# A change to a kernel

A Trainium2 kernel in Tile for eight cores. Each change is traced through the code before it is run; then its result is given, and at the end why.

## The inputs

From the reference program:

~~~python
D_MODEL = 1024
BATCH = 1
SEQ = 1024
DEPTH = 2
N_MIXERS = 2
N_LRU_LAYERS = (DEPTH + 1) // 2
N_SB_LAYERS = DEPTH // 2
LRU_HEADS = max(4, D_MODEL // 64)
LRU_BLOCK = max(16, (((4 * D_MODEL) // 3) // LRU_HEADS) // 16 * 16)
LRU_WIDTH = LRU_HEADS * LRU_BLOCK
LRU_C = 8.0
CONV_WIDTH = 4
SB_HEAD_DIM = 64
SB_HEADS = max(4, D_MODEL // SB_HEAD_DIM)
SB_WIDTH = SB_HEADS * SB_HEAD_DIM
Q_BLOCK = 128
RMS_EPS = 1e-6
kernel_name = "hybrid_rglru_stickbreaking_trunk"
_drawn_inputs = setup_float32
def setup_float32(seed: int = 0) -> dict:
    key = jax.random.key(0)
    ks = jax.random.split(key, 12)
    f32 = jnp.float32
    x = jax.random.normal(ks[0], (BATCH, SEQ, D_MODEL), f32)
    norm_g = 1.0 + 0.02 * jax.random.normal(ks[1], (DEPTH, D_MODEL), f32)
    final_norm_g = 1.0 + 0.02 * jax.random.normal(ks[2], (D_MODEL,), f32)
    lru_w_in = jax.random.normal(ks[3], (N_LRU_LAYERS, D_MODEL, 2 * LRU_WIDTH), f32) * D_MODEL ** -0.5
    lru_conv_w = jax.random.normal(ks[4], (N_LRU_LAYERS, CONV_WIDTH, LRU_WIDTH), f32) * CONV_WIDTH ** -0.5
    lru_conv_b = 0.01 * jax.random.normal(ks[5], (N_LRU_LAYERS, LRU_WIDTH), f32)
    lru_w_gates = jax.random.normal(ks[6], (N_LRU_LAYERS, LRU_HEADS, LRU_BLOCK, 2 * LRU_BLOCK), f32) * LRU_BLOCK ** -0.5
    lru_b_gates = 0.01 * jax.random.normal(ks[7], (N_LRU_LAYERS, LRU_HEADS, 2 * LRU_BLOCK), f32)
    u = jax.random.uniform(ks[8], (N_LRU_LAYERS, LRU_WIDTH), f32, minval=0.9, maxval=0.999)
    a0 = u ** (1.0 / LRU_C)
    lru_lambda = jnp.log(a0) - jnp.log1p(-a0)
    lru_w_out = jax.random.normal(ks[9], (N_LRU_LAYERS, LRU_WIDTH, D_MODEL), f32) * LRU_WIDTH ** -0.5
    sb_w_in = jax.random.normal(ks[10], (N_SB_LAYERS, D_MODEL, 4 * SB_WIDTH), f32) * D_MODEL ** -0.5
    sb_w_out = jax.random.normal(ks[11], (N_SB_LAYERS, SB_WIDTH, D_MODEL), f32) * SB_WIDTH ** -0.5
    return {"x": x, "norm_g": norm_g, "final_norm_g": final_norm_g,
            "lru_w_in": lru_w_in, "lru_conv_w": lru_conv_w, "lru_conv_b": lru_conv_b,
            "lru_w_gates": lru_w_gates, "lru_b_gates": lru_b_gates, "lru_lambda": lru_lambda,
            "lru_w_out": lru_w_out, "sb_w_in": sb_w_in, "sb_w_out": sb_w_out}
def setup_float32(seed=0):
    import zlib
    import numpy as np
    out = dict(_drawn_inputs(seed))
    spreads = {}
    factors = {'norm_g': 3.594, 'final_norm_g': 2.784, 'lru_b_gates': 8.0}
    for name, (base, spread) in spreads.items():
        noise = np.random.default_rng([zlib.crc32(name.encode()), seed]).standard_normal(out[name].shape)
        drawn = base * np.exp(spread * noise) if base else spread * noise
        out[name] = __import__('jax').numpy.asarray(drawn.astype(out[name].dtype))
    for name, factor in factors.items():
        out[name] = (out[name] * factor).astype(out[name].dtype)
    return out
def setup_inputs():
    return {k: jnp.asarray(v).astype(jnp.bfloat16) for k, v in setup_float32(0).items()}
~~~

## The kernel

This version passes the check below.

~~~python
from concourse import mybir
import concourse.bass as bass
from concourse.libnrt import (
    TRN2_NUM_CORES_PER_NODE,
    PhysicalAddress,
    get_dma_mask_from_physical,
    logical_to_physical_core_id,
)
BF = mybir.dt.bfloat16
F32 = mybir.dt.float32
AF = mybir.ActivationFunctionType
OP = mybir.AluOpType
GROUPS = [list(range(8))]
ALL = ("core_a", "core_b", "hbm")
EPS = 1e-6
BIG = 30000.0
def input_shard_spec():
    return {
        "lru_conv_w": (None, None, ALL),
        "lru_conv_b": (None, ALL),
        "lru_w_gates": (None, ALL, None, None),
        "lru_b_gates": (None, ALL, None),
        "lru_lambda": (None, ALL),
    }
def kernel(tc, ins, outs):
    nc = tc.nc
    V, S, G, T, SY = nc.vector, nc.scalar, nc.gpsimd, nc.tensor, nc.sync
    out = outs[0][0]
    x = ins["x"][0]
    from contextlib import ExitStack
    es = ExitStack()
    with es:
        wp = es.enter_context(tc.sbuf_pool(name="wp", bufs=1))
        wo1 = wp.tile([128, 10, 1024], BF, name="wo1")
        wo2 = wp.tile([128, 8, 1024], BF, name="wo2")
        sbw = wp.tile([128, 8, 512], BF, name="sbw")
        sbr = sbw
        h2T = [[wp.tile([128, 8, 2, 128], BF, name=f"h2T{f}{i}") for i in range(2)] for f in range(2)]
        rB = [wp.tile([128, 8, 65], F32, name=f"rB{f}") for f in range(2)]
        rbo = [wp.tile([128, 65], F32, name=f"rbo{f}") for f in range(2)]
        vr = [wp.tile([128, 4], F32, name=f"vr{f}") for f in range(2)]
        x2b = [[wp.tile([128, 256], BF, name=f"x2b{f}{i}") for i in range(2)] for f in range(2)]
        h2o = [[wp.tile([128, 2, 128], BF, name=f"h2o{f}{i}") for i in range(2)] for f in range(2)]
        xown = wp.tile([128, 2, 512], BF, name="xown")
        x2 = [wp.tile([128, 512], F32, name=f"x2{f}") for f in range(2)]
        fg = wp.tile([128, 512], BF, name="fg")
        sel2 = wp.tile([128, 128], F32, name="sel2")
        yg = [wp.tile([80, 8, 2, 64], BF, name=f"yg{f}") for f in range(2)]
        og = [wp.tile([128, 8, 64], BF, name=f"og{c}") for c in range(2)]
        ob = [wp.tile([128, 512], BF, name=f"ob{c}") for c in range(2)]
        sq2 = wp.tile([128, 512], BF, name="sq2")
        ident = wp.tile([128, 128], BF, name="ident")
        identf = wp.tile([128, 128], F32, name="identf")
        negtri = wp.tile([128, 128], BF, name="negtri")
        selw = wp.tile([128, 255], BF, name="selw")
        ygr = [wp.tile([128, 5, 2, 64], BF, name=f"ygr{f}") for f in range(2)]
        ogr = [wp.tile([128, 8, 64], BF, name=f"ogr{c}") for c in range(2)]
        kA = wp.tile([128, 2, 1024], BF, name="kA")
        qA = wp.tile([128, 2, 1024], BF, name="qA")
        mhalf = wp.tile([128, 8], F32, name="mhalf")
        stat2 = wp.tile([128, 8], F32, name="stat2")
        prm = wp.tile([128, 28], F32, name="prm")
        prmb = wp.tile([128, 28], BF, name="prmb")
        lru = ExitStack()
        lp = lru.enter_context(tc.sbuf_pool(name="lp", bufs=1))
        psm = lru.enter_context(tc.psum_pool(name="psm", bufs=5))
        pst = lru.enter_context(tc.psum_pool(name="pst", bufs=3))
        xs = [lp.tile([128, 1024], BF, name=f"x{i}") for i in range(8)]
        xT = [lp.tile([128, 8, 512], BF, name=f"xT{i}") for i in range(2)]
        wir = [lp.tile([128, 8, 160], BF, name=f"wir{i}") for i in range(2)]
        wx = lp.tile([128, 8, 2, 128], BF, name="wx")
        wc = lp.tile([128, 8, 128], BF, name="wc")
        rstdB = [lp.tile([128, 512], F32, name=f"rstdB{i}") for i in range(2)]
        xbs = [lp.tile([80, 1040], BF, name=f"xbs{i}") for i in range(2)]
        xc = [lp.tile([96, 1024], BF, name=f"xc{i}") for i in range(2)]
        wg = lp.tile([96, 2, 160], BF, name="wg")
        praw = [lp.tile([n, 128], BF, name=f"praw{i}") for i, n in enumerate((8, 2, 10, 8))]
        L = lp.tile([80, 2], F32, name="L")
        m4L = lp.tile([80, 2], F32, name="m4L")
        p2L = lp.tile([80, 2], F32, name="p2L")
        diag = lp.tile([80, 8, 80], BF, name="diag")
        ssq = [lp.tile([128, 4], F32, name=f"ssq{i}") for i in range(2)]
        rs = [lp.tile([128, 4], F32, name=f"rs{i}") for i in range(2)]
        thg = [lp.tile([80, 512], BF, name=f"thg{h}") for h in range(2)]
        junk = lp.tile([128, 512], BF, name="junk")
        sqj = lp.tile([128, 1024], BF, name="sqj")
        def quad(name, dt):
            return [[lp.tile([80, 512], dt, name=f"{name}{h}{f}") for f in range(2)] for h in range(2)]
        thr, thi, av = quad("thr", F32), quad("thi", BF), quad("av", F32)
        Wv = thr
        sg, p1, qq = quad("sg", BF), quad("p1", BF), quad("qq", BF)
        gs = [[lp.tile([96, 512], BF, name=f"gs{h}{f}") for f in range(2)] for h in range(2)]
        hh, sW = quad("hh", BF), quad("sW", BF)
        def warm(n):
            pw = psm.tile([128, 512], F32, name="pw", tag="m")
            for _ in range(n):
                T.matmul(pw[:], lhsT=junk[:, 0:128], rhs=junk[:], start=True, stop=True)
        ms = ExitStack()
        ms.enter_context(tc.manual_schedule())
        V.memset(ident[:], 1.0)
        V.memset(praw[1][:], 0.0)
        V.memset(praw[2][:], 0.0)
        V.memset(junk[:], 0.0)
        S.dma_start(out=praw[1][0:2, 0:80], in_=ins["lru_lambda"][0].rearrange("(h p) -> h p", p=80))
        S.activation(L[:], junk[0:80, 0:2], AF.Softplus)
        for i in range(4):
            SY.dma_start(out=xs[i][:], in_=x[128 * i:128 * i + 128, :])
        SY.dma_start(out=praw[0][:], in_=ins["norm_g"][0].rearrange("(k p) -> k p", p=128))
        SY.dma_start(out=praw[2][0:8, 0:80], in_=ins["lru_conv_w"][0].rearrange("k (h p) -> (k h) p", p=80))
        SY.dma_start(out=praw[2][8:10, 0:80], in_=ins["lru_conv_b"][0].rearrange("(h p) -> h p", p=80))
        pid = G.partition_id()
        G.affine_select(out=ident[:], in_=ident[:], pattern=[[1, 128]], base=0, channel_multiplier=-1,
                        compare_op=OP.is_equal, fill=0.0)
        def load_wi(p):
            G.dma_start(out=wir[p][:, :, 0:160], in_=ins["lru_w_in"][0][:, bass.ds(pid * 160 + 1280 * p, 160)].rearrange("(k p) c -> p k c", p=128))
        load_wi(0)
        load_wi(1)
        G.memset(mhalf[:], -0.5)
        G.memset(xc[0][64:96], 1.0)
        G.memset(xc[1][64:96], 1.0)
        V.memset(wx[:, :, :, 80:96], 0.0)
        def selects():
            G.memset(negtri[:], -1.0)
            G.affine_select(out=negtri[:], in_=negtri[:], pattern=[[-1, 128]], base=0, channel_multiplier=1,
                            compare_op=OP.is_gt, fill=0.0)
            for h in range(2):
                rows = slice(64 - 64 * h, 96 - 64 * h)
                G.memset(kA[rows, h], -1.0)
                G.affine_select(out=kA[rows, h].rearrange("p (j s) -> p j s", s=128),
                                in_=kA[rows, h].rearrange("p (j s) -> p j s", s=128),
                                pattern=[[-1, 8], [0, 128]], base=0, channel_multiplier=1,
                                compare_op=OP.is_gt, fill=0.0)
        def load_sbw(w):
            G.dma_start(out=sbr[:, :, 128 * w:128 * w + 128],
                        in_=ins["sb_w_in"][0][:, bass.ds(pid * 128 + 1024 * w, 128)].rearrange("(k p) c -> p k c", p=128))
        V.tensor_copy(identf[:], ident[:])
        V.tensor_copy(sel2[:], ident[:])
        V.tensor_copy(sel2[0:64, 64:128], ident[0:64, 0:64])
        V.tensor_copy(sel2[64:128, 0:64], ident[64:128, 64:128])
        V.memset(xbs[0][:, 0:3], 0.0)
        V.memset(xbs[1][:, 0:3], 0.0)
        warm(5)
        def rsqrt(dst, src, n):
            V.tensor_scalar(out=src, in0=src, scalar1=1.0 / 1024.0, scalar2=EPS, op0=OP.mult, op1=OP.add)
            G.tensor_tensor(out=dst, in0=src, in1=mhalf[:, 0:n], op=OP.pow)
        def SQ(i):
            S.activation(sqj[:], xs[i][:], AF.Square, accum_out=ssq[i // 4][:, i % 4:i % 4 + 1])
        def TR(i):
            pt = pst.tile([128, 8, 128], BF, name="pt")
            for k in range(8):
                T.transpose(pt[:, k], xs[i][:, 128 * k:128 * k + 128], ident[:])
            V.tensor_copy(xT[i // 4][:, :, 128 * (i % 4):128 * (i % 4) + 128], pt[:])
        def BC(hf):
            pb = psm.tile([128, 512], F32, name="pb", tag="m")
            for i in range(4):
                T.matmul(pb[:, 128 * i:128 * i + 128], lhsT=rs[hf][:, i:i + 1].to_broadcast([128, 128]),
                         rhs=identf[:], start=True, stop=True)
            V.tensor_copy(rstdB[hf][:], pb[:])
        lhs = {(0, 0): lambda k: wx[:, k, 0, 0:80], (0, 1): lambda k: wx[:, k, 0, 0:112], (1, 0): lambda k: wx[:, k, 1],
               (1, 1): lambda k: wx[:, k, 1, 0:112], (2, 0): lambda k: wc[:, k], (2, 1): lambda k: wc[:, k]}
        rows = {(0, 0): 80, (0, 1): 112, (1, 0): 128, (1, 1): 112, (2, 0): 128, (2, 1): 128}
        def inproj(w, hf, bc=None, ps=None, ks=range(8)):
            if ps is None:
                ps = psm.tile([128, 512], F32, name="ps", tag="m")
            for k in ks:
                T.matmul(ps[0:rows[w, hf]], lhsT=lhs[w, hf](k), rhs=xT[hf][:, k], start=(k == 0), stop=(k == 7))
                if bc is not None and k == 5:
                    BC(bc)
            return ps
        def XBE(ps, h, f):
            V.tensor_tensor(out=xbs[h][:, 3 + 512 * f:3 + 512 * f + 512], in0=ps[0:80], in1=rstdB[f][0:80], op=OP.mult)
        def GX(ps, f, h):
            V.tensor_tensor(out=gs[h][f][64:80], in0=ps[96:112], in1=rstdB[f][96:112], op=OP.mult)
        pcs = {}
        def CONV(h, f, bias=True):
            pc = psm.tile([80, 512], F32, name="pc", tag="m")
            for k in range(4):
                T.matmul(pc[:], lhsT=diag[:, 2 * k + h], rhs=xbs[h][:, 512 * f + k:512 * f + k + 512], start=(k == 0), stop=(k == 3))
            pcs[h, f] = pc
            if bias:
                BIAS(h, f)
        def BIAS(h, f):
            pc = pcs[h, f]
            V.tensor_scalar(out=xc[h][0:80, 512 * f:512 * f + 512], in0=pc[:], scalar1=prm[0:80, 18 + h:19 + h], scalar2=None, op0=OP.add)
        def GATES(h, f):
            t = slice(512 * f, 512 * f + 512)
            pr = psm.tile([80, 512], F32, name="pr", tag="m")
            T.matmul(pr[:], lhsT=wg[0:81, h, 0:80], rhs=xc[h][0:81, t], start=True, stop=True)
            pi = psm.tile([80, 512], F32, name="pi", tag="m")
            T.matmul(pi[:], lhsT=wg[0:81, h, 80:160], rhs=xc[h][0:81, t], start=True, stop=True)
            S.activation(thr[h][f][:], pr[:], AF.Tanh, scale=0.5)
            S.activation(thi[h][f][:], pi[:], AF.Tanh, scale=0.5)
            S.activation(av[h][f][:], thr[h][f][:], AF.Exp, scale=m4L[:, h:h + 1], bias=m4L[:, h:h + 1])
            S.activation(Wv[h][f][:], thr[h][f][:], AF.Tanh, scale=p2L[:, h:h + 1], bias=p2L[:, h:h + 1])
        def P1(h, f):
            t = slice(512 * f, 512 * f + 512)
            G.tensor_scalar(out=thi[h][f][:], in0=thi[h][f][:], scalar1=1.0, scalar2=1.0, op0=OP.mult, op1=OP.add)
            G.tensor_tensor(out=p1[h][f][:], in0=thi[h][f][:], in1=xc[h][0:80, t], op=OP.mult)
        def SQRT(h, f):
            S.activation(sW[h][f][:], Wv[h][f][:], AF.Sqrt, scale=0.25)
        def QQ(h, f):
            V.scalar_tensor_tensor(out=qq[h][f][:], in0=av[h][f][:], scalar=1.0, in1=p1[h][f][:], op0=OP.add, op1=OP.mult)
        def SCAN(h, f):
            V.tensor_tensor(out=qq[h][f][:], in0=sW[h][f][:], in1=qq[h][f][:], op=OP.mult)
            V.tensor_tensor_scan(out=hh[h][f][:], data0=av[h][f][:], data1=qq[h][f][:],
                                 initial=(0.0 if f == 0 else hh[h][0][:, 511:512]), op0=OP.mult, op1=OP.add)
        def GE(pg, h, f):
            r = slice(64 * h, 64 * h + 64)
            V.tensor_tensor(out=gs[h][f][0:64], in0=pg[r], in1=rstdB[f][r], op=OP.mult)
        def TG(h, f):
            if f == 0:
                S.activation(thg[h][:], gs[h][f][0:80], AF.Tanh, scale=0.5)
                G.tensor_scalar(out=thg[h][:], in0=thg[h][:], scalar1=0.5, scalar2=0.5, op0=OP.mult, op1=OP.add)
                G.tensor_tensor(out=sg[h][f][:], in0=thg[h][:], in1=gs[h][f][0:80], op=OP.mult)
            else:
                S.activation(sg[h][f][:], gs[h][f][0:80], AF.Silu)
        def YG(h, f):
            V.tensor_tensor(out=yg[f][:, :, h], in0=hh[h][f][:].rearrange("p (s t) -> p s t", t=64),
                            in1=sg[h][f][:].rearrange("p (s t) -> p s t", t=64), op=OP.mult)
        def foldsb(k):
            V.tensor_scalar(out=sbw[:, k], in0=sbr[:, k], scalar1=prm[:, 20 + k:21 + k], scalar2=None, op0=OP.mult)
        def fold(ks):
            for k in ks:
                V.tensor_scalar(out=wx[:, k, :, 0:80], in0=wir[0][:, k].rearrange("p (h c) -> p h c", h=2), scalar1=prm[:, k:k + 1],
                                scalar2=None, op0=OP.mult)
        def foldg():
            w4 = wir[1][:].rearrange("p k (h c) -> p k h c", h=2)
            for h in range(2):
                V.tensor_tensor(out=wx[:, :, 1 - h, 96:112], in0=w4[:, :, h, 64:80],
                                in1=prmb[:, 0:8].unsqueeze(2).to_broadcast([128, 8, 16]), op=OP.mult)
            V.tensor_copy(wx[:, :, 1, 112:128], wx[:, :, 0, 96:112])
        def foldc():
            w4 = wir[1][:].rearrange("p k (h c) -> p k h c", h=2)
            for k in range(8):
                G.tensor_scalar(out=wc[:, k].rearrange("p (h c) -> p h c", h=2), in0=w4[:, k, :, 0:64], scalar1=prm[:, k:k + 1],
                                scalar2=1.0, op0=OP.mult, op1=OP.mult)
        def small(i, n, lo):
            pp = psm.tile([128, n], BF, name="pp", tag="m")
            T.transpose(pp[:], praw[i][:], ident[0:n, 0:n])
            V.tensor_copy(prm[:, lo:lo + n], pp[:])
            V.tensor_copy(prmb[:, lo:lo + n], pp[:])
        for i in range(4):
            SQ(i)
            if i == 0:
                for m in range(4, 8):
                    SY.dma_start(out=xs[m][:], in_=x[128 * m:128 * m + 128, :])
                SY.dma_start(out=praw[3][:], in_=ins["norm_g"][1].rearrange("(k p) -> k p", p=128))
                SY.dma_start(out=wg[0:80], in_=ins["lru_w_gates"][0].rearrange("h i o -> i h o"))
                SY.dma_start(out=wg[80:81], in_=ins["lru_b_gates"][0].unsqueeze(0))
                for R in range(8):
                    SY.dma_start(out=wo1[16 * R:16 * R + 16],
                                 in_=ins["lru_w_out"][0][R * 160:R * 160 + 160].rearrange("(b a) d -> a b d", a=16))
            TR(i)
            if i == 0:
                small(1, 2, 8)
                S.activation(L[:], prm[0:80, 8:10], AF.Softplus, scale=-1.0)
        small(0, 8, 0)
        warm(1)
        fold(range(5))
        rsqrt(rs[0][:], ssq[0][:], 4)
        fold(range(5, 8))
        for i in range(4, 8):
            SQ(i)
        xh = x.rearrange("(f s) c -> s f c", f=2)
        for n in range(2):
            G.dma_start(out=xown[64 * n:64 * n + 64], in_=xh[bass.ds(pid * 64, 64), :, 512 * n:512 * n + 512])
        for n in range(2):
            SY.dma_start(out=fg[64 * n:64 * n + 64], in_=ins["final_norm_g"][512 * n:512 * n + 512].unsqueeze(0).to_broadcast([64, 512]))
        V.tensor_scalar(out=m4L[:], in0=L[:], scalar1=-4.0, scalar2=None, op0=OP.mult)
        V.tensor_scalar(out=p2L[:], in0=L[:], scalar1=2.0, scalar2=None, op0=OP.mult)
        x00 = inproj(0, 0)
        foldc()
        small(2, 10, 10)
        foldg()
        V.tensor_tensor(out=diag[:], in0=ident[0:80, 0:80].unsqueeze(1).to_broadcast([80, 8, 80]),
                        in1=prmb[0:80, 10:18].unsqueeze(2).to_broadcast([80, 8, 80]), op=OP.mult)
        BC(0)
        XBE(x00, 0, 0)
        x10 = inproj(1, 0)
        CONV(0, 0, False)
        XBE(x10, 1, 0)
        BIAS(0, 0)
        CONV(1, 0)
        rsqrt(rs[1][:], ssq[1][:], 4)
        GATES(0, 0)
        P1(0, 0)
        load_sbw(0)
        V.tensor_tensor(out=gs[0][0][64:96], in0=x10[96:128], in1=rstdB[0][96:128], op=OP.mult)
        TR(4)
        GATES(1, 0)
        P1(1, 0)
        gd = psm.tile([128, 512], F32, name="gd", tag="m")
        T.matmul(gd[0:16], lhsT=ident[64:96, 80:96], rhs=gs[0][0][64:96], start=True, stop=True)
        TR(5)
        BC(1)
        g0 = inproj(2, 0)
        V.tensor_copy(gs[1][0][64:80], gd[0:16])
        TR(6)
        GE(g0, 0, 0)
        GE(g0, 1, 0)
        TG(0, 0)
        TG(1, 0)
        TR(7)
        load_sbw(1)
        load_sbw(3)
        QQ(0, 0)
        SQRT(0, 0)
        SQRT(1, 0)
        x01 = inproj(0, 1)
        QQ(1, 0)
        XBE(x01, 0, 1)
        SCAN(0, 0)
        YG(0, 0)
        SCAN(1, 0)
        YG(1, 0)
        GX(x01, 1, 1)
        x11 = inproj(1, 1, ks=range(4))
        CONV(0, 1)
        inproj(1, 1, ps=x11, ks=range(4, 8))
        g1 = inproj(2, 1)
        small(3, 8, 20)
        GATES(0, 1)
        with tc.collective(replica_groups=GROUPS, sems=8,
                           shared_outs=[t[:] for t in (*ygr, *h2T[0], *h2T[1], *rB)]) as cc:
            sA, sH, sR = cc.sems[0:2], cc.sems[2:6], cc.sems[6:8]
            def a2a1(f):
                n = cc.remote_dma_broadcast_einops(ygr[f][:], yg[f][:], remote_sem=sA[f],
                                                   rearrange="R (b a) S h t -> S (R a) b h t", sizes={"a": 16})
                cc.wait_inc(sA[f], n, acquire=[ygr[f][:]])
            def omm(f, i, po):
                for j in range(10):
                    for n in range(2):
                        T.matmul(po[64 * n:64 * n + 64], lhsT=ygr[f][:, j % 5, j // 5],
                                 rhs=wo1[:, j, 512 * n + 256 * i:512 * n + 256 * i + 256], start=(j == 0), stop=(j == 9))
                V.tensor_tensor(out=x2b[f][i][:], in0=po[:], in1=xown[:, f, 256 * i:256 * i + 256], op=OP.add)
            na = {}
            def otr(f, i, pt):
                for k in range(2):
                    T.transpose(pt[:, k], x2b[f][i][:, 128 * k:128 * k + 128], ident[:])
                S.copy(h2o[f][i][:], pt[:])
                na[f, i] = cc.remote_dma_broadcast_einops(h2T[f][i][:], h2o[f][i][:], remote_sem=sH[2 * f + i],
                                                          repeat="R p k t -> S p R k t")
            def ostat(f, po):
                for i in range(2):
                    t = slice(256 * i, 256 * i + 256)
                    V.tensor_tensor(out=x2[f][:, t], in0=po[i][:], in1=xown[:, f, t], op=OP.add)
                S.activation(sq2[:], x2[f][:], AF.Square, accum_out=stat2[:, f:f + 1])
            def orstd(f, p1_):
                T.matmul(p1_, lhsT=sel2[:], rhs=stat2[:, f:f + 1], start=True, stop=True)
                V.tensor_scalar(out=stat2[:, f:f + 1], in0=p1_, scalar1=1.0 / 1024.0, scalar2=EPS, op0=OP.mult, op1=OP.add)
                G.tensor_tensor(out=rbo[f][:, 64:65], in0=stat2[:, f:f + 1], in1=mhalf[:, 0:1], op=OP.pow)
            def orB(f, p2_):
                T.matmul(p2_, lhsT=rbo[f][0:64, 64:65].to_broadcast([64, 128]), rhs=identf[0:64, 0:64], start=True, stop=True)
                V.tensor_copy(rbo[f][:, 0:64], p2_)
                n = cc.remote_dma_broadcast_einops(rB[f][:], rbo[f][:], remote_sem=sR[f], repeat="R p t -> S p R t")
                cc.wait_inc(sR[f], n, acquire=[rB[f][:]])
                V.tensor_copy(vr[f][0:64], rB[f][0:64, 0::2, 64])
                V.tensor_copy(vr[f][64:128], rB[f][64:128, 1::2, 64])
            def hwait(f, i):
                cc.wait_inc(sH[2 * f + i], na[f, i], acquire=[h2T[f][i][:]])
            a2a1(0)
            load_sbw(2)
            P1(0, 1)
            XBE(x11, 1, 1)
            GX(x11, 1, 0)
            CONV(1, 1)
            GE(g1, 0, 1)
            GE(g1, 1, 1)
            po0 = [psm.tile([128, 256], F32, name="po", tag="m")]
            omm(0, 0, po0[0])
            GATES(1, 1)
            otr(0, 0, pst.tile([128, 2, 128], BF, name="pt2", tag="pt"))
            po0.append(psm.tile([128, 256], F32, name="po", tag="m"))
            omm(0, 1, po0[1])
            otr(0, 1, pst.tile([128, 2, 128], BF, name="pt2", tag="pt"))
            P1(1, 1)
            ostat(0, po0)
            QQ(0, 1)
            pb = psm.tile([128, 512], F32, name="pb2", tag="m")
            orstd(0, pb[:, 0:1])
            pb = psm.tile([128, 512], F32, name="pb2", tag="m")
            orB(0, pb[:, 0:64])
            selects()
            SQRT(0, 1)
            SQRT(1, 1)
            QQ(1, 1)
            for k in range(8):
                foldsb(k)
            TG(0, 1)
            TG(1, 1)
            SCAN(0, 1)
            YG(0, 1)
            SCAN(1, 1)
            YG(1, 1)
            a2a1(1)
            V.memset(qA[:], 0.0)
            V.memset(selw[:], 0.0)
            V.memset(selw[:, 127:128], 1.0)
            for h in range(2):
                o = 64 - 64 * h
                V.tensor_copy(kA[o + 32:o + 64, h], kA[o:o + 32, h])
            lru.close()
            ap = es.enter_context(tc.sbuf_pool(name="ap", bufs=1))
            ar = es.enter_context(tc.sbuf_pool(name="ar", bufs=6))
            ph = ExitStack()
            pa = es.enter_context(tc.psum_pool(name="pa", bufs=2))
            pz = es.enter_context(tc.psum_pool(name="pz", bufs=2))
            pm = ph.enter_context(tc.psum_pool(name="pm", bufs=2))
            qP = ap.tile([128, 1024], BF, name="qP")
            kP = ap.tile([128, 1024], BF, name="kP")
            vT = ap.tile([128, 8, 128], BF, name="vT")
            sgt = ap.tile([128, 1024], BF, name="sgt")
            gt = ap.tile([128, 1024], BF, name="gt")
            tg = ap.tile([128, 1024], BF, name="tg")
            x3 = [ap.tile([128, 512], F32, name=f"x3{c}") for c in range(2)]
            sr = ap.tile([128, 4], F32, name="sr")
            epst = ap.tile([128, 1], F32, name="epst")
            oall = ap.tile([128, 2, 7, 512], BF, name="oall")
            V.memset(epst[:], EPS)
            def proj(w, c, i, ps):
                for k in range(2):
                    for n in range(2):
                        T.matmul(ps[:], lhsT=sbw[:, 4 * n + 2 * i + k, 128 * w:128 * w + 128], rhs=h2T[c][i][:, :, k, 64 * n:64 * n + 64],
                                 start=(i == 0 and k == 0 and n == 0), stop=(i == 1 and k == 1 and n == 1))
                return ps
            def rBc(c):
                return rB[c][:, :, 0:64]
            def c4(ap_):
                return ap_.rearrange("p (r t) -> p r t", t=64)
            def evq(ps, c):
                V.scalar_tensor_tensor(out=c4(qP[:, 512 * c:512 * c + 512]), in0=c4(ps[:]), scalar=0.125, in1=rBc(c), op0=OP.mult, op1=OP.mult)
            def evk(ps, c):
                V.tensor_tensor(out=c4(kP[:, 512 * c:512 * c + 512]), in0=c4(ps[:]), in1=rBc(c), op=OP.mult)
            def evg(ps, c):
                V.tensor_tensor(out=c4(gt[:, 512 * c:512 * c + 512]), in0=c4(ps[:]), in1=rBc(c), op=OP.mult)
            def pad(c):
                for h in range(2):
                    r = slice(64 * h, 64 * h + 64)
                    t = slice(512 * c, 512 * c + 512)
                    V.tensor_copy(qA[r, h, t], qP[r, t])
                    V.tensor_copy(kA[r, h, t], kP[r, t])
            blist = [(c, j) for c in range(2) for j in range(4 * c + 4)]
            blocks = {}
            def geom(c, j):
                lo = max(128 * j, 512 * c)
                return lo, 512 * (c + 1) - lo
            def phase1(c, j):
                lo, w = geom(c, j)
                z = pz.tile([128, 2, 512], F32, name="z", tag="z")
                for h in range(2):
                    r = slice(64 * h, 64 * h + 64)
                    T.matmul(z[:, h, 0:w], lhsT=kP[r, 128 * j:128 * j + 128], rhs=qP[r, lo:lo + w], start=True, stop=True)
                spf = ap.tile([128, 2, w], F32, name=f"spf{c}_{j}")
                sp = ap.tile([128, 2, w], BF, name=f"sp{c}_{j}")
                S.activation(spf[:], z[:, :, 0:w], AF.Softplus)
                if 128 * j >= 512 * c:
                    G.affine_select(out=sp[:, :, 0:128], in_=spf[:, :, 0:128], pattern=[[0, 2], [1, 128]], base=0,
                                    channel_multiplier=-1, compare_op=OP.is_gt, fill=0.0)
                    G.affine_select(out=spf[:, :, 0:128], in_=spf[:, :, 0:128], pattern=[[0, 2], [1, 128]], base=0,
                                    channel_multiplier=-1, compare_op=OP.is_gt, fill=BIG)
                    if w > 128:
                        V.tensor_copy(sp[:, :, 128:w], spf[:, :, 128:w])
                else:
                    G.tensor_copy(sp[:], spf[:])
                blocks[c, j] = (spf, sp)
            pR = {}
            def rsum(c):
                pR = pa.tile([128, 512], F32, name="pR", tag="av")
                m = 2 * c + 2
                for j in range(m):
                    for g in range(2):
                        for h in range(2):
                            o = 64 - 64 * h + 32 * g
                            i = j + m * g
                            lo, w = geom(c, i)
                            T.matmul(pR[o:o + 32, 512 - w:512], lhsT=selw[:, 127 - i:159 - i], rhs=blocks[c, i][1][:, h],
                                     start=(j == 0), stop=(j == m - 1))
                for h in range(2):
                    o = 64 - 64 * h
                    if c == 0:
                        V.tensor_copy(qA[o:o + 32, h, 0:256], pR[o:o + 32, 0:256])
                        V.tensor_copy(qA[o:o + 64, h, 256:512], pR[o:o + 64, 256:512])
                    else:
                        V.tensor_copy(qA[o:o + 64, h, 512:1024], pR[o:o + 64])
            pv = {}
            def vproj(j):
                c = j // 4
                if j % 4 == 0:
                    pv[c] = pa.tile([128, 4, 128], F32, name="pv", tag="av")
                m = 0
                for i in range(2):
                    for k in range(2):
                        for n in range(2):
                            for o in range(2):
                                T.matmul(pv[c][64 * o:64 * o + 64, j % 4], lhsT=h2T[c][i][:, 2 * (j % 4) + o, k, 64 * n:64 * n + 64],
                                         rhs=sbw[:, 4 * n + 2 * i + k, 256:384], start=(m == 0), stop=(m == 7))
                            m += 1
                if j % 4 == 3:
                    V.tensor_tensor(out=vT[:, 4 * c:4 * c + 4], in0=pv[c][:], in1=vr[c][:].unsqueeze(2).to_broadcast([128, 4, 128]), op=OP.mult)
            hwait(0, 0)
            hwait(0, 1)
            q0 = pm.tile([128, 512], F32, name="pq", tag="mm")
            k0 = pm.tile([128, 512], F32, name="pq", tag="mm")
            g0 = pa.tile([128, 512], F32, name="pg", tag="av")
            for i in range(2):
                for w, ps in ((0, q0), (1, k0), (3, g0)):
                    proj(w, 0, i, ps)
            evq(q0, 0)
            evk(k0, 0)
            evg(g0, 0)
            z = pz.tile([128, 2, 512], F32, name="po1", tag="z")
            po1 = [z[:, i, 0:256] for i in range(2)]
            omm(1, 0, po1[0])
            omm(1, 1, po1[1])
            zt = pz.tile([128, 2, 1024], BF, name="pt1", tag="z")
            vproj(0)
            for i in range(2):
                otr(1, i, zt[:, i, 0:256].rearrange("p (k t) -> p k t", k=2))
            vproj(1)
            ostat(1, po1)
            V.memset(oall[:], 0.0)
            vproj(2)
            vproj(3)
            pb = pz.tile([128, 2, 512], F32, name="pb1", tag="z")
            orstd(1, pb[:, 0, 0:1])
            pad(0)
            phase1(0, 0)
            orB(1, pb[:, 1, 0:64])
            hwait(1, 0)
            hwait(1, 1)
            G.dma_start(out=wo2[:], in_=ins["sb_w_out"][0].rearrange("(k p) d -> p k d", p=128))
        with tc.collective(replica_groups=GROUPS, sems=5, shared_outs=[t[:] for t in (*ogr, oall)]) as cc:
            sO, sF = cc.sems[0:2], cc.sems[2:5]
            phase1(0, 1)
            phase1(0, 2)
            phase1(0, 3)
            q1 = pm.tile([128, 512], F32, name="pq", tag="mm")
            k1 = pm.tile([128, 512], F32, name="pq", tag="mm")
            for i in range(2):
                for w, ps in ((0, q1), (1, k1)):
                    proj(w, 1, i, ps)
            evq(q1, 1)
            evk(k1, 1)
            vproj(4)
            phase1(1, 0)
            phase1(1, 1)
            vproj(5)
            vproj(6)
            phase1(1, 2)
            phase1(1, 3)
            vproj(7)
            rsum(0)
            pad(1)
            phase1(1, 4)
            phase1(1, 5)
            g1 = pa.tile([128, 512], F32, name="pg", tag="av")
            for i in range(2):
                proj(3, 1, i, g1)
            evg(g1, 1)
            phase1(1, 6)
            phase1(1, 7)
            pav, zs = {}, []
            def scores(c, j):
                lo, w = geom(c, j)
                spf, sp = blocks[c, j]
                z = (pz, pz, pz3)[len(zs) % 3].tile([128, 2, 512], F32, name="z2", tag="z")
                zs.append(z)
                for h in range(2):
                    T.matmul(z[:, h, 0:w], lhsT=kA[:, h, 128 * j:128 * j + 128], rhs=qA[:, h, lo:lo + w], start=True, stop=False)
                    T.matmul(z[:, h, 0:w], lhsT=negtri[:], rhs=sp[:, h], start=False, stop=True)
                V.tensor_tensor(out=spf[:], in0=z[:, :, 0:w], in1=spf[:], op=OP.subtract)
                att = ar.tile([128, 2, 512], BF, name="att")
                S.activation(att[:, :, 0:w], spf[:], AF.Exp)
                blocks[c, j] = att
            def av_(c, j):
                lo, w = geom(c, j)
                if c not in pav:
                    pav[c] = pa.tile([128, 512], F32, name="pav", tag="av")
                for h in range(2):
                    T.matmul(pav[c][64 * h:64 * h + 64, 512 - w:512], lhsT=vT[:, j, 64 * h:64 * h + 64], rhs=blocks[c, j][:, h, 0:w],
                             start=(j == 0), stop=(j == 4 * c + 3))
            def ogout(c):
                t = slice(512 * c, 512 * c + 512)
                V.tensor_tensor(out=og[c][:].rearrange("p s t -> p (s t)"), in0=pav[c][:], in1=sgt[:, t], op=OP.mult)
                n = cc.remote_dma_broadcast_einops(ogr[c][:], og[c][:], remote_sem=sO[c], rearrange="R p S t -> S p R t")
                cc.wait_inc(sO[c], n, acquire=[ogr[c][:]])
            def gate(c):
                t = slice(512 * c, 512 * c + 512)
                S.activation(tg[:, t], gt[:, t], AF.Tanh, scale=0.5)
                G.tensor_scalar(out=tg[:, t], in0=tg[:, t], scalar1=0.5, scalar2=0.5, op0=OP.mult, op1=OP.add)
                G.tensor_tensor(out=sgt[:, t], in0=tg[:, t], in1=gt[:, t], op=OP.mult)
            ph.close()
            pz3 = es.enter_context(tc.psum_pool(name="pz3", bufs=1))
            order = [(0, j) for j in range(4)] + [(1, j) for j in range(8)]
            def S_(*idx):
                for i in idx:
                    scores(*order[i])
            def A_(*idx):
                for i in idx:
                    av_(*order[i])
            gate(0)
            S_(0, 1)
            rsum(1)
            S_(2)
            gate(1)
            S_(3)
            A_(0)
            S_(4, 5)
            A_(1, 2)
            S_(6, 7)
            A_(3, 4)
            ogout(0)
            S_(8, 9)
            A_(5, 6)
            S_(10, 11)
            A_(7, 8, 9, 10, 11)
            ogout(1)
            def o2mm(c, po, lo, w):
                for R in range(8):
                    for n in range(2):
                        T.matmul(po[64 * n:64 * n + 64], lhsT=ogr[c][:, R], rhs=wo2[:, R, 512 * n + lo:512 * n + lo + w],
                                 start=(R == 0), stop=(R == 7))
                t = slice(lo, lo + w)
                V.tensor_tensor(out=x3[c][:, t], in0=po, in1=x2[c][:, t], op=OP.add)
            def arms(m, sends, waited):
                for arm in tc.SwitchCoreId([mybir.EngineType.Pool], n=TRN2_NUM_CORES_PER_NODE):
                    rank = arm.logical % 8
                    first = arm.logical - rank
                    phys = [logical_to_physical_core_id(first + r, arm.node_id_4, trn_type="TRN2") for r in range(8)]
                    masks = [get_dma_mask_from_physical(p, phys[0]) for p in phys]
                    if rank == 0:
                        if m == 0:
                            cc.wait_entry_barrier(synchronizes=[oall[:]])
                        c, lo, w = waited
                        cc.wait_inc(sF[m], sum(bin(k).count("1") for k in masks[1:]), acquire=[oall[:, c, :, lo:lo + w]])
                    else:
                        pa_ = PhysicalAddress.from_phys(phys[0], node_id=arm.node_id_4)
                        for sem, c, lo, w in sends:
                            cc.remote_dma(oall[:, c, rank - 1, lo:lo + w], ob[c][:, lo:lo + w], remote_sem=sF[sem],
                                          pid=pa_.pnc, routing_id=pa_.rid, dma_engine_mask=masks[rank])
            def store(c, lo, w):
                for n in range(2):
                    d = slice(512 * n + lo, 512 * n + lo + w)
                    SY.dma_start(out=out[512 * c + 64:512 * c + 512, d].rearrange("(r t) d -> t r d", t=64),
                                 in_=oall[64 * n:64 * n + 64, c, :, lo:lo + w])
            def own(c):
                for n in range(2):
                    SY.dma_start(out=out[512 * c:512 * c + 64, 512 * n:512 * n + 512], in_=ob[c][64 * n:64 * n + 64])
            po = pa.tile([128, 512], F32, name="po2", tag="av")
            o2mm(0, po[:], 0, 512)
            S.activation(sq2[:], x3[0][:], AF.Square, accum_out=stat2[:, 4:5])
            S.activation(sr[:, 2:3], epst[:], AF.Sqrt)
            pb = pz3.tile([128, 2, 512], F32, name="pb3", tag="z")
            T.matmul(pb[:, 0, 0:1], lhsT=sel2[:], rhs=stat2[:, 4:5], start=True, stop=True)
            S.activation(sr[:, 0:1], pb[:, 0, 0:1], AF.Sqrt, bias=epst[:], scale=1.0 / 1024.0)
            V.reciprocal(sr[:, 1:2], sr[:, 0:1])
            V.scalar_tensor_tensor(out=ob[0][:], in0=x3[0][:], scalar=sr[:, 1:2], in1=fg[:], op0=OP.mult, op1=OP.mult)
            for i in range(2):
                t = slice(256 * i, 256 * i + 256)
                po = pz.tile([128, 2, 512], F32, name="po3", tag="z")
                o2mm(1, po[:, 0, 0:256], 256 * i, 256)
                S.activation(sq2[:, t], x3[1][:, t], AF.Square, accum_out=stat2[:, 5 + i:6 + i])
            V.tensor_tensor(out=x3[1][:, 0:256], in0=x3[1][:, 0:256], in1=fg[:, 0:256], op=OP.mult)
            for i in range(2):
                T.matmul(pb[:, 1, 0:1], lhsT=sel2[:], rhs=stat2[:, 5 + i:6 + i], start=(i == 0), stop=(i == 1))
            S.activation(sr[:, 2:3], pb[:, 1, 0:1], AF.Sqrt, bias=epst[:], scale=1.0 / 1024.0)
            V.reciprocal(sr[:, 3:4], sr[:, 2:3])
            V.tensor_scalar(out=ob[1][:, 0:256], in0=x3[1][:, 0:256], scalar1=sr[:, 3:4], scalar2=None, op0=OP.mult)
            V.scalar_tensor_tensor(out=ob[1][:, 256:512], in0=x3[1][:, 256:512], scalar=sr[:, 3:4], in1=fg[:, 256:512], op0=OP.mult, op1=OP.mult)
            arms(0, [(0, 0, 0, 512)], (0, 0, 512))
            arms(1, [(1, 1, 0, 256), (2, 1, 256, 256)], (1, 0, 256))
            arms(2, [], (1, 256, 256))
        own(0)
        store(0, 0, 512)
        own(1)
        store(1, 0, 256)
        store(1, 256, 256)
        ms.close()
~~~

## The check

Each version is built for the chip and then run in the instruction-level simulator with its race detector on. The run must end, and the outputs must be finite and agree with the reference within bounds. A version can fail by a data race, a semaphore race, a deadlock, NaN or inf, wrong values, a read of memory that it has not written, or a refusal by the build. The simulator fills memory that was never written with NaN and refuses most reads of bytes that still belong to an earlier tile. Tile gives a tile its slot at its first write; tiles of one tag take their slots in the order in which the code first writes them, while other ready work may be reordered; a deadlock over slots is found when the kernel is built. The race detector takes semaphore waits and drains, with what follows from them, as order. Queue order serves between TensorE's matmuls and transposes, except in the row-tile case below; on another engine it does not order a compute instruction's write after an earlier compute instruction's read, whatever the distance. It also counts as data races, when nothing orders them, two engines on one PSUM bank and 32-partition quadrant, reads included; two matmuls from different row tiles of one tiling mode into one bank and quadrant; and two Pool instructions in which different Q7 cores both read or both write the same 16 partitions, the cores being counted from each operand's start partition. A wait on an engine's compute instruction covers its earlier compute instructions. Most reads of SBUF or PSUM bytes last written under another tensor's name are refused, padding included.

## Change 1, to the kernel above

~~~diff
--- before.py
+++ after.py
@@ -281,44 +281,45 @@
         XBE(x10, 1, 0)
         BIAS(0, 0)
         CONV(1, 0)
+        load_sbw(0)
+        load_sbw(1)
         rsqrt(rs[1][:], ssq[1][:], 4)
         GATES(0, 0)
         P1(0, 0)
-        load_sbw(0)
+        load_sbw(3)
         V.tensor_tensor(out=gs[0][0][64:96], in0=x10[96:128], in1=rstdB[0][96:128], op=OP.mult)
         TR(4)
         GATES(1, 0)
         P1(1, 0)
         gd = psm.tile([128, 512], F32, name="gd", tag="m")
         T.matmul(gd[0:16], lhsT=ident[64:96, 80:96], rhs=gs[0][0][64:96], start=True, stop=True)
+        g0 = inproj(2, 0)
+        V.tensor_copy(gs[1][0][64:80], gd[0:16])
         TR(5)
         BC(1)
-        g0 = inproj(2, 0)
-        V.tensor_copy(gs[1][0][64:80], gd[0:16])
-        TR(6)
         GE(g0, 0, 0)
         GE(g0, 1, 0)
+        TR(6)
         TG(0, 0)
         TG(1, 0)
         TR(7)
-        load_sbw(1)
-        load_sbw(3)
+        load_sbw(2)
         QQ(0, 0)
         SQRT(0, 0)
         SQRT(1, 0)
         x01 = inproj(0, 1)
         QQ(1, 0)
-        XBE(x01, 0, 1)
         SCAN(0, 0)
         YG(0, 0)
         SCAN(1, 0)
         YG(1, 0)
+        XBE(x01, 0, 1)
+        x11 = inproj(1, 1)
         GX(x01, 1, 1)
-        x11 = inproj(1, 1, ks=range(4))
+        XBE(x11, 1, 1)
         CONV(0, 1)
-        inproj(1, 1, ps=x11, ks=range(4, 8))
-        g1 = inproj(2, 1)
-        small(3, 8, 20)
+        GX(x11, 1, 0)
+        g1 = inproj(2, 1, ks=range(3))
         GATES(0, 1)
         with tc.collective(replica_groups=GROUPS, sems=8,
                            shared_outs=[t[:] for t in (*ygr, *h2T[0], *h2T[1], *rB)]) as cc:
@@ -334,10 +335,10 @@
                                  rhs=wo1[:, j, 512 * n + 256 * i:512 * n + 256 * i + 256], start=(j == 0), stop=(j == 9))
                 V.tensor_tensor(out=x2b[f][i][:], in0=po[:], in1=xown[:, f, 256 * i:256 * i + 256], op=OP.add)
             na = {}
-            def otr(f, i, pt):
+            def otr(f, i, pt, eng=S):
                 for k in range(2):
                     T.transpose(pt[:, k], x2b[f][i][:, 128 * k:128 * k + 128], ident[:])
-                S.copy(h2o[f][i][:], pt[:])
+                (S.copy if eng is S else V.tensor_copy)(h2o[f][i][:], pt[:])
                 na[f, i] = cc.remote_dma_broadcast_einops(h2T[f][i][:], h2o[f][i][:], remote_sem=sH[2 * f + i],
                                                           repeat="R p k t -> S p R k t")
             def ostat(f, po):
@@ -354,25 +355,23 @@
                 V.tensor_copy(rbo[f][:, 0:64], p2_)
                 n = cc.remote_dma_broadcast_einops(rB[f][:], rbo[f][:], remote_sem=sR[f], repeat="R p t -> S p R t")
                 cc.wait_inc(sR[f], n, acquire=[rB[f][:]])
-                V.tensor_copy(vr[f][0:64], rB[f][0:64, 0::2, 64])
-                V.tensor_copy(vr[f][64:128], rB[f][64:128, 1::2, 64])
             def hwait(f, i):
                 cc.wait_inc(sH[2 * f + i], na[f, i], acquire=[h2T[f][i][:]])
             a2a1(0)
-            load_sbw(2)
             P1(0, 1)
-            XBE(x11, 1, 1)
-            GX(x11, 1, 0)
+            for k in (0, 1, 4, 5):
+                foldsb(k)
+            po0 = [psm.tile([128, 256], F32, name="po", tag="m") for _ in range(2)]
+            omm(0, 0, po0[0])
+            omm(0, 1, po0[1])
+            otr(0, 0, pst.tile([128, 2, 128], BF, name="pt2", tag="pt"), V)
+            otr(0, 1, pst.tile([128, 2, 128], BF, name="pt2", tag="pt"), V)
             CONV(1, 1)
-            GE(g1, 0, 1)
-            GE(g1, 1, 1)
-            po0 = [psm.tile([128, 256], F32, name="po", tag="m")]
-            omm(0, 0, po0[0])
+            inproj(2, 1, ps=g1, ks=range(3, 6))
             GATES(1, 1)
-            otr(0, 0, pst.tile([128, 2, 128], BF, name="pt2", tag="pt"))
-            po0.append(psm.tile([128, 256], F32, name="po", tag="m"))
-            omm(0, 1, po0[1])
-            otr(0, 1, pst.tile([128, 2, 128], BF, name="pt2", tag="pt"))
+            inproj(2, 1, ps=g1, ks=range(6, 8))
+            for k in (2, 3, 6, 7):
+                foldsb(k)
             P1(1, 1)
             ostat(0, po0)
             QQ(0, 1)
@@ -381,11 +380,11 @@
             pb = psm.tile([128, 512], F32, name="pb2", tag="m")
             orB(0, pb[:, 0:64])
             selects()
+            GE(g1, 0, 1)
+            GE(g1, 1, 1)
             SQRT(0, 1)
             SQRT(1, 1)
             QQ(1, 1)
-            for k in range(8):
-                foldsb(k)
             TG(0, 1)
             TG(1, 1)
             SCAN(0, 1)
@@ -496,6 +495,8 @@
                                          rhs=sbw[:, 4 * n + 2 * i + k, 256:384], start=(m == 0), stop=(m == 7))
                             m += 1
                 if j % 4 == 3:
+                    V.tensor_copy(vr[c][0:64], rB[c][0:64, 0::2, 64])
+                    V.tensor_copy(vr[c][64:128], rB[c][64:128, 1::2, 64])
                     V.tensor_tensor(out=vT[:, 4 * c:4 * c + 4], in0=pv[c][:], in1=vr[c][:].unsqueeze(2).to_broadcast([128, 4, 128]), op=OP.mult)
             hwait(0, 0)
             hwait(0, 1)
~~~

### Trace

1. The diff, in order.
   - Prologue: `load_sbw(0)`, `load_sbw(1)` and `load_sbw(3)` move earlier, and `load_sbw(2)` moves out of the collective to just after `TR(7)`. All write `sbw` columns 128w to 128w+127.
   - `g0 = inproj(2, 0)` and the copy out of `gd` move above `TR(5)`; `TR(6)` moves below the two `GE` calls (psm tag "m", pst tag "pt").
   - `XBE(x01, 0, 1)` moves after `YG(1, 0)`. `x11` becomes one unbroken group, with `XBE(x11, 1, 1)` and `GX(x11, 1, 0)` brought ahead.
   - `g1` becomes k 0..2 before the collective, then k 3..5, then k 6..7.
   - `small(3, 8, 20)` is removed.
   - `otr` gains `eng`; `S.copy` becomes `V.tensor_copy` for f = 0.
   - The two `vr` copies leave `orB` and go into `vproj` at `j % 4 == 3`.
   - In the collective, both `po` tiles come before `CONV(1, 1)`; `foldsb` is split into k = 0,1,4,5 and k = 2,3,6,7 and moved earlier; `GE(g1, ...)` moves below `selects()`.

2. The `sbw` loads. `foldsb(k)` reads `sbr[:, k]`, which is `sbw[:, k]`, all 512 columns. These need w = 0, 1, 2 and 3. In the new text the calls are 0, 1 (after `CONV(1, 0)`), 3 (after `P1(0, 0)`) and 2 (after `TR(7)`), so all four precede the first `foldsb`. Both sides carry the one name `sbw`, so Tile's tracked read-after-write dependency supplies the wait on each DMA.

3. `g0` and `gd`. `inproj(2, 0)` reads `wc` and `xT[0]`; the latter is filled by `TR(0)` to `TR(3)`. `wc` comes from `foldc()`, written earlier. The `gd` copy reads rows 0..15, which the `gd` matmul wrote. `GE` reads `rstdB[0]` from `BC(0)`. `TR(6)` writes `xT[1]` columns 256..383, first needed by `x01`, which is still later. These hold.

4. `x01` and `x11`. `XBE(x01, 0, 1)` writes `xbs[0]` columns 515..1026, and `CONV(0, 1)` reads 512..1026 afterwards. `GX(x01, 1, 1)` reads PSUM rows 96..111; `rows[0, 1]` is 112, so they are written. `GX(x11, 1, 0)` likewise, since `rows[1, 1]` is 112. `rstdB[1]` comes from `BC(1)`. Each multiply has one PSUM and one SBUF input, so the limit of one PSUM tensor input is kept.

5. Does the split `g1` lose its accumulation? The calls give k = 0 start, k = 1..6 neither, k = 7 stop, all on one `ps`, which owns its bank. `xT[1]` and `wc` are not rewritten between. Other groups in the interval use other tiles, so no other `first_mm` clears these bits; the sum is complete at k = 7, before `GE(g1, 0, 1)`.

6. Can tag "m" with five buffers lock? The first writes run x01, x11, pc01, g1, pr, pi, po, po, pc11, pr, pi, pb2, pb2. After the two `po`: g1, po, po are live and the first pr, pi end at their Tanh reads. pc11 takes one of those two slots and is freed by `BIAS(1, 1)`; the next pr takes the other, and the next pi takes pc11's. At most five are live: g1, po, po, pr, pi. The first pb2 follows the Tanh reads and `ostat`. With slots drawn from a free pool, no cycle appears.

7. `otr` on the Vector engine. `pt2` is bf16 in PSUM and is read only; VectorE may read any dtype there. `h2o` is SBUF bf16. The transposes read `x2b[0][i]`, which `omm(0, i)` writes first. `omm` waits on `a2a1(0)`, which reads only `yg[0]`, made before by `YG(0, 0)` and `YG(1, 0)`. No wait points forward.

8. The `vr` move. For c = 0 the copies run in `vproj(3)`, after `orB(0)`, whose `cc.wait_inc(sR[f], n, acquire=[rB[f][:]])` remains. For c = 1 they run in `vproj(7)`, in the second collective, after `orB(1)` ended its wait in the first. `vr[c]` has no reader before them. Rows 0..63 and 64..127 are both written.

9. The removed `small(3, 8, 20)`. What did it write? `V.tensor_copy(prm[:, lo:lo + n], pp[:])` with lo = 20, n = 8: `prm` columns 20..27, from `praw[3]`, the second `norm_g` row. Who writes those columns now? The remaining calls are `small(1, 2, 8)` for columns 8..9, `small(0, 8, 0)` for 0..7, and `small(2, 10, 10)` for 10..19. No memset touches `prm`, and no added line calls `small(3, ...)`. Columns 20..27 therefore have no writer.

10. Who reads them? `foldsb(k)` takes `scalar1=prm[:, 20 + k:21 + k]`. The first call is k = 0: column 20 on 128 partitions. Then k = 1, 4, 5 read 21, 24, 25; k = 2, 3, 6, 7 read 22, 23, 26, 27. All eight are unwritten. `praw[3]` is still loaded by its DMA but nothing transposes it. `prm` is in `wp`, opened first and never closed before this point, so no earlier tile supplies old bytes: the simulator's fill there is NaN.

11. What follows if that read were let through? `sbw[:, k]` becomes NaN times the weights, then `proj` and `vproj` spread NaN through q, k, v and the gate to the output. That is a consequence of the same read, met later than the read itself.

12. Weighing. Loads, slots, accumulation, semaphores and the `vr` move all close. The one fault is certain on every schedule: `foldsb(0)`, right after `P1(0, 1)`, reads `prm` column 20, whose only writer was deleted. The forecast is a failure as a read of never-written memory, with NaN in the output as the next likeliest form of the same fault.

Verdict before the run: it reads memory that it has not written, or goes out of bounds (chance of passing: 2 in 100).

### Result

The version read memory that it had not written, or went out of bounds.

~~~text
concourse.bass_interp.WorkerFailure: Worker process crashed during simulation: 1 (exit code 1), 2 (exit code 1), 3 (exit code 1), 4 (exit code 1), 5 (exit code 1), 6 (exit code 1), 7 (exit code 1), 8 (exit code 1)
Worker 1 raised RuntimeError: Attempt to read data for sbuf tensor prm_142 (id: 51) accessed memory that's uninitialized
(The other workers' errors are in this exception's `raised`, and on stderr.)
~~~

## Trying a fix

Steps 9, 10 and 12 found this fault. The uninitialized sbuf tensor `prm_142` that worker 1 names is `prm`, read by `foldsb`. A repair can write columns 20 to 27 before `foldsb(0)`; the place after the partial `g1` keeps every reordering.

~~~diff
--- before.py
+++ after.py
@@ -321,4 +321,5 @@
         GX(x11, 1, 0)
         g1 = inproj(2, 1, ks=range(3))
+        small(3, 8, 20)
         GATES(0, 1)
         with tc.collective(replica_groups=GROUPS, sems=8,
~~~

The transpose of `praw[3]` again fills all eight columns before any `foldsb`. Its `pp` takes one more tag "m" slot while `g1` is open, but in another bank, so the open sum keeps its bits. Two Vector copies free it without needing later work; x01 and x11 are already read, so five slots suffice. The remaining risk is a race among the moved lines that the first stop hid, which looks small. Chance of passing: 91 in 100.

The patched version passed the check.

The pass confirms that `prm` columns 20 to 27 now have a writer and that the extra `pp` tile fits tag "m"; the patched version was not run on a chip. The patch cures the fault: the second `norm_g` row reaches `foldsb` again. It gives up only the removal of the `small` call. After `a2a1(0)`, before the first `foldsb`, is by the code another place to mend, but it was not run. No hunk was tested alone.

## Why change 1 failed

The deciding rule is in the check's text: memory must be written before it is read. In the passing kernel `small(3, 8, 20)`, written before `GATES(0, 1)`, protected the same `foldsb` lines. The reader follows from the code, since nothing but `foldsb` reads those eight columns.

On a chip (not run) the code shows harm: each slice of `sbw` would be scaled by whatever bytes lie in those columns.

The trace in hindsight. The forecast was right, and for the real cause. Steps 9 and 10 decided it: the columns of the remaining `small` calls add up to 0 through 19, and `foldsb` reads 20 through 27.

Step 8 is false in "after `orB(1)` ended its wait in the first": `cc.wait_inc` by default executes nothing and ends no wait. It declares the count, and later reads of `rB[1]`, the moved copies among them, wait for it. The conclusion about `vr` is unaffected.

The patched version keeps every other hunk, so the simulator's pass covers the load moves, the split `g1` group and the `vr` move that steps 2 to 8 closed. It adds one `pp` tile of tag "m" between the first part of `g1` and `GATES(0, 1)`, which step 6 did not have to count.

To carry over. When a change drops a call that writes all or part of a tile, list what the call wrote, and for each part that is still read find another writer before its first read.
